# A change to a kernel

A Trainium2 kernel in raw Bass. Each change is traced through the code before it is run; then its result is given, and at the end why.

## The inputs

From the reference program:

~~~python
D_MODEL = 1024
BATCH = 1
SEQ = 1024
DEPTH = 2
GRID_W = 64
CTX_LEN = 256
HEAD_DIM = 64
ROPE_THETA = 10000.0
EPS = 1e-6
ATTN_SCALE = HEAD_DIM ** -0.5
Q_BLOCK = 128
ATT_WIDTH = D_MODEL // 2
ATT_HEADS = ATT_WIDTH // HEAD_DIM
ATT_KV_HEADS = ATT_HEADS // 4
ATT_GROUP = ATT_HEADS // ATT_KV_HEADS
ATT_KV_WIDTH = ATT_KV_HEADS * HEAD_DIM
POOL_WINDOWS = (2, 4, 8, 16)
POOL_WIDTH = D_MODEL // 4
POOL_GROUP_DIM = POOL_WIDTH // len(POOL_WINDOWS)
NA_WIDTH = D_MODEL // 4
NA_HEADS = NA_WIDTH // HEAD_DIM
NA_KH_MAX = 8
NA_KW = 16
MIX_WIDTH = ATT_WIDTH + POOL_WIDTH + NA_WIDTH
IN_SPLITS = (ATT_WIDTH, ATT_KV_WIDTH, ATT_KV_WIDTH, ATT_WIDTH,
             POOL_WIDTH, POOL_WIDTH,
             NA_WIDTH, NA_WIDTH, NA_WIDTH, NA_WIDTH)
IN_OFFSETS = tuple(int(o) for o in np.cumsum((0,) + IN_SPLITS))
IN_WIDTH = IN_OFFSETS[-1]
SPLIT_POINTS = IN_OFFSETS[1:-1]
DEPTH_2 = 1
CHUNK = 64
PLE_DIM = 256
FOX_HEADS = 8
FOX_HEAD_DIM = 64
RWKV_HEADS = 8
DECAY_LORA = 64
def setup_inputs(seed=0):
    out = dict(first_inputs(seed))
    for name, value in second_inputs(seed + 1).items():
        if name != "x":
            out[name + "_2"] = value
    return out
def setup_inputs(seed=0):
    import zlib
    import numpy as np
    out = dict(_drawn_inputs(seed))
    spreads = {}
    factors = {'att_q_gain': 8.0,
     'att_k_gain': 8.0,
     'pool_scale': 3.705,
     'na_q_gain': 8.0,
     'na_k_gain': 8.0,
     'na_rpb': 8.0,
     'k_k_2': 3.84,
     'gn_g_2': 4.255,
     'gn_b_2': 22.029,
     'g_ple_2': 200.0,
     'g_ffn_2': 3.304,
     'conv_b_2': 3.218,
     'p_2': 8.0,
     'w_ple_gate_2': 8.0,
     'w_ple_up_2': 8.0}
    for name, (base, spread) in spreads.items():
        noise = np.random.default_rng([zlib.crc32(name.encode()), seed]).standard_normal(out[name].shape)
        drawn = base * np.exp(spread * noise) if base else spread * noise
        out[name] = __import__('jax').numpy.asarray(drawn.astype(out[name].dtype))
    for name, factor in factors.items():
        out[name] = (out[name] * factor).astype(out[name].dtype)
    return out
~~~

## The kernel

This version passes the check below. Parts that the changes do not touch are left out, as marked.

~~~python
from contextlib import ExitStack
import concourse.bass as bass
import numpy as np
from concourse import mybir
ACT = mybir.ActivationFunctionType
ALU = mybir.AluOpType
AX_X = mybir.AxisListType.X
F32 = mybir.dt.float32
F32R = mybir.dt.float32r
P = 128
D = 1024
KD = D // P
SEQ = 1024
CTX = 256
TOK = SEQ + CTX
HD = 64
# ... lines 17 to 28 left out
CHUNK = 64
D_FF = 2816
FF_TILES = D_FF // P
FOX_TILES = 4
C_LOW = 32
R_TILES = 4
R_ALL = 3 * R_TILES + 2
R_HEADS = 2 * R_TILES
N_CHUNKS = SEQ // CHUNK
LEVELS = 6
GN_EPS = 64e-5
DECAY_RATE = float(np.exp(-0.5))
def constants():
# ... lines 42 to 67 left out
    i, tt = np.arange(P)[:, None] % CHUNK, np.arange(CHUNK)[None]
# ... lines 69 to 94 left out
class Counter:
    def __init__(self, eng, sem):
        self.eng, self.sem, self.n = eng, sem, 0
    def done(self, ins):
        self.n = self.n + 1
        ins.then_inc(self.sem, 1)
        self.eng.wait_ge(self.sem, self.n)
class Program:
    def __init__(self, nc, ins, out, stack):
        self.nc, self.ins, self.out, self.stack = nc, ins, out, stack
        self.acc = stack.enter_context(nc.psum_tensor("acc", [P, 2, 3 * BANK], F32))
        self.aux = stack.enter_context(nc.psum_tensor("aux", [P, 2, BANK], F32))
# ... lines 107 to 115 left out
    def pair(self, st, name, shape, side="left"):
        return (self.sbuf(st, name + "_hi", shape, F32R, side), self.sbuf(st, name + "_lo", shape, F32R, side))
    def sem(self, name):
        self.names += 1
        self.semaphores.append(self.nc.alloc_semaphore(f"{name}_{self.names}"))
        return self.semaphores[-1]
# ... lines 122 to 141 left out
    def __init__(self, pg, st, nk, ahead=None):
# ... lines 143 to 155 left out
    def __init__(self, pg, st, nk, tiles, raw=None, side="left", extra=()):
        self.pg, self.tiles, self.extra = pg, tiles, extra
# ... lines 158 to 211 left out
    for b, halves in ((0, (w.half_loaded, w.loaded[0])), (1, (w.loaded[1],))):
# ... lines 213 to 234 left out
def multiply(pg, pe, w, rhs, acc, chunks, nk, acc_ready, acc_free, n, turns=1, maker=None, beside=None):
# ... lines 236 to 297 left out
def gemm_store(pg, w_of, n, rhs, z, chunks, nk=KD, func=None, loads=()):
# ... lines 299 to 328 left out
def gemm_residual(pg, cn, w_of, n, rhs, x, parts, nk, store=None, squares=None, maker_in=None, beside_in=None, x_source=None, ahead=None, following=None, late=False):
# ... lines 330 to 459 left out
        self.pg, self.cn, self.x, self.h, self.gain, self.u, self.rstd_all = pg, cn, x, h, gain, u, rstd_all
# ... lines 461 to 473 left out
        nc, pg = self.pg.nc, self.pg
# ... lines 475 to 480 left out
        nc, pg = self.pg.nc, self.pg
# ... lines 482 to 507 left out
def part_tiles(pg, tiles, dst, loads=()):
# ... lines 509 to 530 left out
def head_norm(pg, cn, jobs, width, rope):
    nc, I = pg.nc, pg.ins
# ... lines 533 to 535 left out
    with ExitStack() as st:
# ... lines 537 to 544 left out
        rot_ready, rot_used, level_ready, done = pg.sem("rot_ready"), pg.sem("rot_used"), pg.sem("level_ready"), pg.sem("done")
        with nc.Block() as block:
# ... lines 547 to 589 left out
            def _(dve):
# ... lines 591 to 597 left out
                def turn(j):
                    z, gain = jobs[j]
                    dve.wait_ge(rot_ready, j + 1)
                    if j >= 1:
                        dve.wait_ge(done, j)
# ... lines 603 to 605 left out
                    nc.vector.tensor_tensor(z[:, 0:SEQ], level[:], turned[:], ALU.add).then_inc(done, 1)
# ... lines 607 to 613 left out
                if rope:
                    dve.wait_ge(done, n)
            if rope:
                @block.gpsimd
                def _(pool):
                    for j, (z, gain) in enumerate(jobs):
                        pool.wait_ge(normed, j + 1)
                        if j >= 1:
                            pool.wait_ge(done, j)
# ... lines 623 to 626 left out
def pair_attention(pg, cn, pairs, q_cols, totals, ring, first_idle, beside=None, mask=None, parts=None):
# ... lines 628 to 632 left out
    for p, pair in enumerate(pairs):
        first_exp.append(len(exps))
        for q0, qn, tiles in pair.blocks:
# ... lines 636 to 658 left out
    at = 2 * len(exps)
    for b in reversed(range(len(blocks))):
        first, last, p, q0, qn = blocks[b]
        at = min(at - 1, 2 * first - 3)
# ... lines 663 to 699 left out
    with ExitStack() as st:
# ... lines 701 to 724 left out
        halves = (slice(0, HD), slice(HD, P))
# ... lines 726 to 734 left out
        with nc.Block() as block:
# ... lines 736 to 827 left out
            def _(act):
                def prep(p, i):
                    pair, b, cols = pairs[p], p % 2, slice(0, pairs[p].q.shape[-1])
                    if i == 0 and p >= 2:
                        act.wait_ge(scored, first_exp[p - 1])
                    hh, rows = i // 2 % 2, halves[i // 2 % 2]
                    if p == 0 and i >= 2:
                        return
                    if i < 4:
                        dst = qs[rows, b, hh, cols] if i % 2 == 0 else q2[0:HD, b, hh, cols]
                        nc.scalar.copy(dst, pair.q[rows]).then_inc(q_rounded, 1)
                    else:
                        nc.scalar.copy(ks[halves[i % 2], b, hh, :], pair.k[rows]).then_inc(k_rounded, 1)
                def copy_row(b):
                    first, last, p, q0, qn = blocks[b]
                    act.wait_ge(row_made, b + 1)
                    nc.scalar.copy(q2[HD:HD + 1, p % 2, :, q0:q0 + qn], pg.aux[0:1, :, 0:qn]).then_inc(row_copied, 1)
# ... lines 845 to 875 left out
            def _(dve):
                def first_copies():
                    pair, cols, rows = pairs[0], slice(0, pairs[0].q.shape[-1]), halves[1]
                    for hh in range(2 if own_keys else 0):
                        for half in range(2):
                            nc.vector.tensor_copy(ks[halves[half], 0, hh, :], pair.k[halves[hh]]).then_inc(first_copied, 1)
                    nc.vector.tensor_copy(qs[rows, 0, 1, cols], pair.q[rows]).then_inc(first_copied, 1)
                    nc.vector.tensor_copy(q2[0:HD, 0, 1, cols], pair.q[rows]).then_inc(first_copied, 1)
                def part_pair(p, hh):
                    pair, b, cols, rows, other = pairs[p], p % 2, slice(0, pairs[p].q.shape[-1]), halves[hh], halves[1 - hh]
# ... lines 886 to 889 left out
                    nc.vector.tensor_tensor(qs[other, b, hh, cols], pair.q[rows], full(qs[rows, b, hh, cols]), ALU.subtract).then_inc(q_parted, 1)
                    if own_keys:
# ... lines 892 to 895 left out
                        nc.vector.tensor_tensor(k2[0:HD, b, hh, :], pair.k[rows], full(ks[rows, b, hh, :]), ALU.subtract).then_inc(k_parted, 1)
# ... lines 897 to 947 left out
            def _(pool):
                pool_rounded, pool_parted = pg.sem("pool_rounded"), pg.sem("pool_parted")
                n_parted = 0
                if own_keys:
                    pool.wait_ge(first_copied, 6)
                    nc.gpsimd.memset(full(k2[HD:HD + 1]), 1.0).then_inc(ones_made, 1)
                    pool.wait_ge(ones_made, 1)
                for e in sorted(pool_adds):
# ... lines 956 to 973 left out
                    for b in part_after.get(e, ()):
# ... lines 975 to 977 left out
                        nc.gpsimd.tensor_tensor(hi, out, pg.ones[:].to_broadcast([P, qn]), ALU.mult).then_inc(pool_rounded, 1)
# ... lines 979 to 982 left out
def attention_operands(pg, cn, l, mix, na, v_tok, k_twice, k_rest, table, inner, gates_in):
    nc, I = pg.nc, pg.ins
# ... lines 985 to 996 left out
    with ExitStack() as st:
# ... lines 998 to 1007 left out
        with nc.Block() as block:
# ... lines 1009 to 1062 left out
            def _(act):
                for i in range(2):
                    for half in range(2):
# ... lines 1066 to 1068 left out
                        nc.scalar.copy(k_twice[half * HD:(half + 1) * HD, i, :], k[i * HD:(i + 1) * HD]).then_inc(rounded, 1)
# ... lines 1070 to 1077 left out
            def _(dve):
                across = lambda m: m[:].unsqueeze(1).to_broadcast([P, NA_SLOTS, GRID_W])
                nc.vector.memset(full(k_rest[HD:HD + 1]), 1.0).then_inc(rest_cleared, 1)
# ... lines 1081 to 1100 left out
def neighbour_attention(pg, cn, units, v_of, pooling_in, ahead):
    nc = pg.nc
    n = len(units)
    rows = (slice(0, HD), slice(HD, P))
    groups, by_dve, by_act, before = [], [], [], [0]
    for i, (p, qb, pieces, bias, tiles) in enumerate(units):
# ... lines 1107 to 1113 left out
    with ExitStack() as st:
# ... lines 1115 to 1117 left out
        ctx_max, neg_max, sums, inv_sums = (pg.sbuf(st, k, [P, 2, 2]) for k in ("ctx_max", "neg_max", "sums", "inv_sums"))
# ... lines 1119 to 1132 left out
        with nc.Block() as block:
# ... lines 1134 to 1182 left out
            def _(dve):
                step = Counter(dve, own)
# ... lines 1185 to 1271 left out
class Modulation:
    def __init__(self, pg, cn, rows, l, mod, given, groups, slots, banks):
        self.pg, self.cn, self.rows, self.l, self.mod, self.groups, self.slots, self.banks = pg, cn, rows, l, mod, groups, slots, banks
# ... lines 1275 to 1284 left out
        tiles = self.pg.ins["w_mod"][self.l, first:first + 4].rearrange("t p k n -> p t k n")
# ... lines 1286 to 1296 left out
    def keep(self, act, i):
        act.wait_ge(self.acc_ready, i + 1)
        self.pg.nc.scalar.copy(self.rows[:, i, :], self.banks[i % 2][:, 0:P]).then_inc(self.copied, 1)
    def turn(self, pe, i):
        pe.wait_ge(self.copied, i + 1)
        self.pg.nc.tensor.transpose(self.banks[i % 2][:, P:2 * P], self.rows[:, i, :], self.cn["ident"][:]).then_inc(self.turned, 1)
# ... lines 1303 to 1308 left out
    def scales(self, dve, after):
        dve.wait_ge(self.added, after)
        step = Counter(dve, self.own)
# ... lines 1312 to 1315 left out
    nc, I = pg.nc, pg.ins
# ... lines 1317 to 1409 left out
class Pooling:
    def __init__(self, pg, st, l, z, out, parts):
        self.pg, self.l, self.z, self.out = pg, l, z, out
# ... lines 1413 to 1429 left out
    def sync(self, sp):
        I, l = self.pg.ins, self.l
# ... lines 1432 to 1434 left out
        for g in range(4):
            h = g % 2 * HD
            sp.dma_start(self.wts[h:h + HD, g // 2, h:h + HD], I["pool_w"][l, g]).then_inc(self.loaded, 16)
    def begin(self, pool):
        self.pg.nc.gpsimd.memset(self.wts[:], 0.0).then_inc(self.cleared, 1)
        self.step = Counter(pool, self.own)
    def advance(self, pool, first, last):
        g, z, step = self.pg.nc.gpsimd, self.z, self.step
        for kind, tile, i in self.plan[first:last]:
# ... lines 1444 to 1459 left out
            else:
# ... lines 1461 to 1465 left out
                else:
                    done = g.tensor_tensor(z[:, tile, s0:s0 + n], mid, z[:, tile, s0:s0 + n], ALU.subtract)
# ... lines 1468 to 1479 left out
def project(pg, cn, l, x, h, mix, na, pool_z, spare, square_parts, mod, gain_x, gain_c, gates_dram, weights, opened):
    nc, I = pg.nc, pg.ins
    last = l == DEPTH - 1
    narrow = MAIN if last else BOTH
    tiles = [(t, mix[:, t], narrow if t < 4 else BOTH) for t in range(6)]
# ... lines 1485 to 1506 left out
        at = s - n_first
# ... lines 1508 to 1528 left out
    with ExitStack() as st:
# ... lines 1530 to 1552 left out
        with nc.Block() as block:
            @block.sync
            def _(sp):
# ... lines 1556 to 1560 left out
                for i, g in enumerate(("att_q_gain", "att_k_gain", "na_q_gain", "na_k_gain")):
                    for half in range(2):
                        sp.dma_start(gains[half * HD:(half + 1) * HD, i:i + 1], I[g][l]).then_inc(small, 16)
# ... lines 1564 to 1735 left out
        self.pg, self.tiles, self.h, self.gates_dram, self.loads = pg, tiles, dst, gates_dram, loads
# ... lines 1737 to 1781 left out
def first_block(pg, cn, x_dram, arena, square_parts, after):
    nc, I = pg.nc, pg.ins
    gates_dram = nc.dram_tensor("mixer_gates", (P, KD, TOK), F32, kind="Internal").ap()
    with ExitStack() as both:
# ... lines 1786 to 1792 left out
        at = 14 * TOK
# ... lines 1794 to 1802 left out
        def next_in(st):
            rows = arena[:, 3 * TOK:3 * TOK + 6 * P].rearrange("p (g n) -> p g n", n=P)
# ... lines 1805 to 1849 left out
        pair_attention(pg, cn, [query_pair(p) for p in range(4)], SEQ + q_ctx * P, [by_head(5), total[:]], 4, 12 if last else 4, by_head(4))
# ... lines 1851 to 2038 left out
def forgetting_attention(pg, cn, q, k, v_tok, c_parts, minus_c, minus_row, causal, parts):
    n_tiles = SEQ // P
    with ExitStack() as st:
        total = pg.sbuf(st, "total", [P, 2, BANK])
        def forgetting_pair(p):
# ... lines 2044 to 2054 left out
            return Pair(q[:, p, :], maxima, blocks, lambda t, hh: v_tok[:, t, (2 * p + hh) * HD:(2 * p + hh + 1) * HD], k=k[:, p, :],
                        bias=lambda t, hh: minus_c[:, t, 2 * p + hh:2 * p + hh + 1])
        pair_attention(pg, cn, [forgetting_pair(p) for p in range(FOX_TILES)], SEQ,
                       [k[:, 0, :].rearrange("p (h n) -> p h n", h=2), total[:]], 3, 24, mask=causal[:, 1, :], parts=parts)
def branches(pg, cn, x, x_store, ahead, names, cols, ops, tail, end_decay, minus_c, drams):
    nc, I = pg.nc, pg.ins
    gates_dram, qk_dram, v_dram, c_dram, bonus_dram = drams
    H = 2 * FOX_TILES
# ... lines 2063 to 2120 left out
    with ExitStack() as st:
        hi, lo = pg.pair(st, "h", [P, KD, SEQ])
        raw_w = pg.sbuf(st, "weights", [P, 2, KD, P])
        pairs = [(ahead.hi, ahead.lo), pg.pair(st, "weights", [P, 2, KD, P])]
        w_hi, w_lo = pairs[1]
        ones = pg.ones[:].to_broadcast([P, KD * P]).rearrange("p (k n) -> p k n", n=P)
# ... lines 2127 to 2129 left out
        bonus, rstd_of = tail[:, 0:BANK], [tail[:, b * BANK:(b + 1) * BANK] for b in (1, 2)]
# ... lines 2131 to 2133 left out
        w_forget = tail[:, 3 * BANK:3 * BANK + KD * H].rearrange("p (k h) -> p k h", h=H)
        keep_mu, gains = (tail[:, 3 * BANK + at:3 * BANK + at + n_cols] for at, n_cols in ((KD * H, R_ALL), (KD * H + R_ALL, 2)))
        forget_bias = tail[0:H, 3 * BANK + KD * H + R_ALL + 2:3 * BANK + KD * H + R_ALL + 3]
        forget_hi, forget_lo = pg.pair(st, "w_forget", [P, KD, H])
# ... lines 2138 to 2170 left out
        small_loads += [(gains[half * HD:(half + 1) * HD, i:i + 1], I[g][0]) for half in range(2) for i, g in enumerate(("g_qnorm_2", "g_knorm_2"))]
        small_loads += [(w_forget, I["w_forget"]), (forget_bias, I["b_f_2"])]
        late_loads = [(low_up[half * HD:(half + 1) * HD, :], I[name][0]) for half, name in enumerate(("w_decay_up_2", "w_aaa_up_2"))]
        late_loads += [(running, I["c_running"][:, 0:BANK])]
        n_small = 16 * len(small_loads)
        with nc.Block() as block:
# ... lines 2177 to 2247 left out
            def _(pe):
                def norm():
# ... lines 2250 to 2263 left out
                    for c in range(2):
# ... lines 2265 to 2267 left out
                        if c == 0:
                            pe.wait_ge(x_inverted, 1)
                            for h in range(2):
                                for t in range(BANK // P):
                                    mm = nc.tensor.matmul(pg.aux[:, h, t * P:(t + 1) * P], pg.rstd[:, 4 * h + t:4 * h + t + 1].to_broadcast([P, P]),
                                                          cn["ident"][:], start=True, stop=True)
                                mm.then_inc(x_spread, 1)
                for kind, i in order:
# ... lines 2276 to 2301 left out
                    elif kind == "low":
# ... lines 2303 to 2309 left out
                        for b in range(2):
                            rows = slice(b * HD, (b + 1) * HD)
                            mm = nc.tensor.matmul(extra[b], low_up[rows, p * P:(p + 1) * P], part(3 * R_TILES, half)[rows], start=True, stop=True)
# ... lines 2313 to 2342 left out
            def _(act):
                step = Counter(act, act_step)
# ... lines 2345 to 2354 left out
                for kind, i in order:
# ... lines 2356 to 2388 left out
                    elif kind == "squash":
# ... lines 2390 to 2392 left out
                        if region == 3 * R_TILES:
                            nc.scalar.activation(part(region, c)[0:HD], part(region, c)[0:HD], ACT.Tanh).then_inc(squashed, 1)
# ... lines 2395 to 2411 left out
                    elif kind == "decay":
                        act.wait_ge(ksum_ready, i + 1)
                        nc.scalar.activation(sq, pg.aux[:, 0, :], ACT.Sqrt, scale=float(HD)).then_inc(krms_ready, 1)
# ... lines 2415 to 2421 left out
                    elif kind == "forget":
# ... lines 2423 to 2429 left out
                        step.n = 2
                        step.done(nc.scalar.activation(soft, logit, ACT.Abs))
                        step.done(nc.scalar.activation(soft, soft, ACT.Exp, scale=-1.0))
# ... lines 2433 to 2438 left out
            def _(dve):
                step = Counter(dve, own)
                tt, stt = nc.vector.tensor_tensor, nc.vector.scalar_tensor_tensor
                def keep(i):
# ... lines 2443 to 2458 left out
                    tt(dst, pg.acc[:, j % 2, c * BANK:(c + 1) * BANK], rstd_of[c], ALU.mult).then_inc(kept, 1)
                def norm():
# ... lines 2461 to 2471 left out
                    tt(forget_lo[:], w_forget, full(forget_hi[:]), ALU.subtract).then_inc(forget_parted, 1)
                for kind, i in order:
# ... lines 2474 to 2495 left out
                    elif kind == "rates":
# ... lines 2497 to 2503 left out
                        tt(sig, total, sig, ALU.subtract).then_inc(total_ready, 1)
                    elif kind == "decay":
# ... lines 2506 to 2509 left out
                        step.done(nc.vector.tensor_scalar(sq, sq, 1e-12, None, ALU.max))
                        step.done(nc.vector.reciprocal(sq, sq))
# ... lines 2512 to 2515 left out
                        step.done(nc.vector.tensor_scalar(total, rate, -1.0, col("k_a_2"), ALU.add, ALU.mult))
                        step.done(stt(k, total, 1.0, k, ALU.add, ALU.mult))
# ... lines 2518 to 2520 left out
                        nc.vector.tensor_copy(end_decay[:, p, half * 8:half * 8 + 8], cur[:, CHUNK - 1::CHUNK]).then_inc(a_done, 1)
# ... lines 2522 to 2527 left out
                    elif kind == "bonus":
                        p, half = divmod(i, 2)
                        dve.wait_ge(rksum_ready, i + 1)
                        stt(bonus, pg.aux[:, 1, :], float(HD), part(2 * R_TILES + p, half), ALU.mult, ALU.mult).then_inc(bonus_ready, 1)
                    elif kind == "forget":
                        dve.wait_ge(scaled, 4 * n_prep)
                        for c in range(2):
                            dve.wait_ge(logits_made, c + 1)
                            tt(logit[:, c * BANK:(c + 1) * BANK], extra[c][0:H], rstd_of[c][0:H], ALU.mult).then_inc(logit_scaled, 1)
                        dve.wait_ge(logs_ready, 1)
                        step.done(stt(logit, logit, 0.0, soft, ALU.min, ALU.subtract))
# ... lines 2539 to 2543 left out
def rwkv_scan(pg, cn, ops, end_decay, tail):
    nc, I = pg.nc, pg.ins
    H, n_tiles, pairs = R_HEADS, SEQ // P, R_TILES
    z, a_in, b_in = ops[:, 0:R_ALL], ops[:, R_ALL:R_ALL + R_TILES], ops[:, R_ALL + R_TILES:]
    BY_B, BY_K, TURN, FIRST, LAST = range(5)
    inner_steps = [BY_B, BY_K, TURN, FIRST]
# ... lines 2550 to 2553 left out
    at = {s: i for i, s in enumerate(inner_steps)}
    def evictions(s):
        if s in (BY_B, BY_K):
# ... lines 2557 to 2563 left out
    for t0 in range(0, n_tiles + 2, 2):
# ... lines 2565 to 2568 left out
        done, begun = 0, 0
        for s in inner_steps:
            for t in (t0, t0 + 1):
                order.append((t, s, None))
                begun += 1
                while done < len(outer_steps) and (done + 1) * 2 * Q <= begun * len(outer_steps):
                    order.append(outer_steps[done])
                    done += 1
    inner_at, used_after, evicted = {}, {}, [0, 0]
    for t, s, _ in order:
        if s is not None:
            inner_at[t, s] = len(inner_at)
            evicted = [a + b for a, b in zip(evicted, evictions(s))]
            used_after[t, s] = evicted
    pool_order = [(t, j) for t0 in range(0, n_tiles, 2) for j in range(LEVELS) for t in (t0, t0 + 1)]
    level_count = {step: i + 1 for i, step in enumerate(pool_order)}
    with ExitStack() as st:
        n_masks = (5 + LEVELS) * CHUNK
        masks = tail[:, 0:n_masks].rearrange("p (m n) -> p m n", n=CHUNK)
        eye, below = masks[:, 2, :], tail[:, (3 + LEVELS) * CHUNK:n_masks]
        by_b, by_k = (pg.sbuf(st, k, [P, 4, 2, H, CHUNK]) for k in ("by_b", "by_k"))
        levels_t = pg.sbuf(st, "level_t", [P, 2, 2, H, CHUNK])
        invs, turned = pg.sbuf(st, "inverse", [P, 2, pairs, 2, CHUNK]), pg.sbuf(st, "g_and_inverse_t", [P, 2, 2, H, CHUNK])
# ... lines 2592 to 2598 stand in the diff
        ps_u = pg.aux[:, :, pairs * CHUNK:2 * pairs * CHUNK]
        ps_y = [pg.acc[:, b, 2 * BANK:2 * BANK + pairs * CHUNK].rearrange("p (a n) -> p a n", n=CHUNK) for b in range(2)]
        loaded, made = pg.sem("masks_loaded"), pg.sem("inner_made")
        used_by_dve, used_by_act = pg.sem("used_by_dve"), pg.sem("used_by_act")
        level_t_ready = pg.sem("level_t_ready")
        x_ready, x_copied, u_ready, u_copied = pg.sem("x_ready"), pg.sem("x_copied"), pg.sem("u_ready"), pg.sem("u_copied")
        sum_ready, state_ready, y_ready, y_copied = pg.sem("sum_ready"), pg.sem("state_ready"), pg.sem("y_ready"), pg.sem("y_copied")
        sum_begun, own = pg.sem("sum_begun"), pg.sem("dve_step")
        halves = (slice(0, CHUNK), slice(CHUNK, P))
        def wait_used(eng, t, s):
            by_dve, by_act = used_after[t, s]
            eng.wait_ge(used_by_dve, by_dve)
            if by_act:
                eng.wait_ge(used_by_act, by_act)
        with nc.Block() as block:
            @block.sync
            def _(sp):
                sp.dma_start(masks, I["c_scan"]).then_inc(loaded, 16)
            @block.tensor
            def _(pe):
                def by_feature(out, lhs, t):
                    for p in range(pairs):
                        for odd in range(2):
                            for ci in range(2):
                                tokens = slice(t * P + ci * CHUNK, t * P + (ci + 1) * CHUNK)
                                mm = nc.tensor.matmul(out[halves[ci], odd, :, p * CHUNK:(p + 1) * CHUNK], lhs[halves[odd], p, tokens],
                                                      ops[halves[odd], p:R_ALL + p + 1:R_ALL, tokens], start=True, stop=True)
                    return mm
                def turn(out, first, of):
                    for p in range(pairs):
                        c0 = first + p % 2 * P
                        mm = nc.tensor.transpose(out[:, p // 2 * BANK + c0:p // 2 * BANK + c0 + P], of(p), cn["ident"][:])
                    return mm
                def inner(t, s):
# ... lines 2633 to 2642 left out
                    elif s == BY_K:
# ... lines 2644 to 2649 left out
                    elif s == FIRST:
# ... lines 2651 to 2653 left out
                        for odd in range(2):
                            mm = nc.tensor.matmul(out[:, odd, 0], below, flat(level_t[:, 0, odd * pairs:(odd + 1) * pairs, :]), start=True, stop=True)
# ... lines 2656 to 2658 left out
                    elif s[0] == "n":
                        for p in range(pairs):
                            for odd in range(2):
                                for ci in range(2):
                                    mm = nc.tensor.matmul(out[halves[ci], odd, 0, p * CHUNK:(p + 1) * CHUNK], inv_t[halves[odd], 2 * p + ci, :],
                                                          g_sb[halves[odd], ci * pairs + p, :], start=True, stop=True)
                    else:
                        j = s[1]
                        turn(dst, 2 * P, both_heads)
                        pe.wait_ge(level_t_ready, level_count[t, j])
                        for p in range(pairs):
                            for ci in range(2):
                                for odd in range(2):
                                    mm = nc.tensor.matmul(out[halves[odd], ci, 0, p * CHUNK:(p + 1) * CHUNK], level_t[halves[ci], j % 2, odd * pairs + p, :],
                                                          inv[halves[ci], p, odd, :], start=True, stop=True)
                    mm.then_inc(made, 1)
                def outer(t, ci, s):
                    n, b, rows = 2 * t + ci, t % 4, halves[ci]
                    pair = lambda ap, p: ap[:, p, n * CHUNK:(n + 1) * CHUNK]
                    both = [(p, odd) for p in range(pairs) for odd in range(2)]
                    column = lambda p, odd: slice((2 * p + odd) * HD, (2 * p + odd + 1) * HD)
# ... lines 2680 to 2711 stand in the diff
                        pe.wait_ge(sum_begun, n + 1)
                        wait_used(pe, t, LAST)
                        for p, odd in both:
                            mm = nc.tensor.matmul(ps_u[rows, odd, p * CHUNK:(p + 1) * CHUNK], whole_t[halves[odd], b, p, ci, :],
                                                  x_sb[halves[odd], p, :], start=False, stop=True, skip_group_check=True)
                        mm.then_inc(u_ready, 1)
                    else:
                        pe.wait_ge(u_copied, n + 1)
                        wait_used(pe, t, BY_B)
                        for p, odd in both:
                            mm = nc.tensor.matmul(ps_s[halves[odd], p, :], tok[rows, b, 0, column(p, odd)], u_sb[rows, odd * pairs + p, :],
                                                  start=False, stop=True, skip_group_check=True)
                        mm.then_inc(sum_ready, 1)
                        for p, odd in both:
                            mm = nc.tensor.matmul(ps_y[n % 2][halves[odd], p, :], u_sb[rows, odd * pairs + p, :], by_b[rows, b, 0, odd * pairs + p, :],
                                                  start=False, stop=True, skip_group_check=True)
                        mm.then_inc(y_ready, 1)
                for t, s_in, s_out in order:
                    if s_in is not None:
                        inner(t, s_in)
# ... lines 2732 to 2734 left out
            def _(dve):
                step = Counter(dve, own)
                tt = nc.vector.tensor_tensor
                nc.vector.memset(state, 0.0).then_inc(state_ready, 1)
                dve.wait_ge(loaded, 16)
                last_column = invs[:].rearrange("p c a b n -> p (c a b) n")[:, :, CHUNK - 1:]
                step.done(nc.vector.tensor_copy(last_column, eye[:, CHUNK - 1:].unsqueeze(1).to_broadcast([P, 4 * pairs, 1])))
                def inner(t, s):
                    c, b = t % 2, t % 4
                    out = half_banks[c]
                    by_head = out[:, :, 0].rearrange("p b (a n) -> p b a n", n=CHUNK)
# ... lines 2746 to 2749 left out
                    if s in (BY_B, BY_K):
                        if t >= 4 and s == BY_B:
                            dve.wait_ge(y_ready, 2 * (t - 3))
                        dst = (by_b, by_k)[s == BY_K]
                        for odd in range(2):
                            tt(dst[:, b, :, odd * pairs:(odd + 1) * pairs, :], out[:, odd].rearrange("p w (a n) -> p w a n", n=CHUNK),
                               masks[:, 0:2].unsqueeze(2).to_broadcast([P, 2, pairs, CHUNK]), ALU.mult).then_inc(used_by_dve, 1)
                    elif s == FIRST:
                        tt(inv[:, :, :, 0:CHUNK - 1], eye[:, 0:CHUNK - 1].unsqueeze(1).unsqueeze(1).to_broadcast([P, 2, pairs, CHUNK - 1]),
                           by_head[:, :, :, 1:], ALU.add).then_inc(used_by_dve, 1)
                    elif s == LAST:
                        nc.vector.tensor_copy(flat(whole_t[:, b, 2:4].rearrange("p a b n -> p (a b) n")), out[:, 1, 0]).then_inc(used_by_dve, 1)
                        nc.vector.tensor_copy(tok[:, b, 2, 2 * P:], out[:, 1, 1]).then_inc(used_by_dve, 1)
                    elif s[0] == "n":
                        tt(inv, inv, by_head, ALU.add).then_inc(used_by_dve, 1)
                    else:
                        nc.vector.tensor_copy(turned[:, c, :, pairs:, :].rearrange("p w h n -> p w (h n)"), out[:, 1]).then_inc(used_by_dve, 1)
                def outer(t, ci, s):
                    n = 2 * t + ci
                    if s == 3:
# ... lines 2770 to 2779 stand in the diff
                    else:
                        inner(t, s_in)
            @block.scalar
            def _(act):
                def inner(t, s):
                    c, b = t % 2, t % 4
                    out = half_banks[c]
                    if evictions(s)[1] == 0:
                        return
                    act.wait_ge(made, inner_at[t, s] + 1)
                    if s == TURN:
                        if t >= 4:
                            act.wait_ge(y_ready, 2 * (t - 3))
                        for i in range(2):
                            nc.scalar.copy(tok[:, b, i, :], region[c][:, i * BANK:(i + 1) * BANK]).then_inc(used_by_act, 1)
                    elif s == LAST:
                        nc.scalar.copy(flat(whole_t[:, b, 0:2].rearrange("p a b n -> p (a b) n")), out[:, 0, 0]).then_inc(used_by_act, 1)
                        nc.scalar.copy(tok[:, b, 2, 0:2 * P], out[:, 0, 1]).then_inc(used_by_act, 1)
                    else:
                        nc.scalar.copy(turned[:, c, :, 0:pairs, :].rearrange("p w h n -> p w (h n)"), out[:, 0]).then_inc(used_by_act, 1)
                def outer(t, ci, s):
                    n, rows = 2 * t + ci, halves[ci]
                    if s == 0:
                        act.wait_ge(x_ready, n + 1)
                        nc.scalar.copy(x_sb[:], ps_x).then_inc(x_copied, 1)
                    elif s == 2:
                        act.wait_ge(u_ready, n + 1)
                        nc.scalar.copy(u_sb[rows].rearrange("p (b a) n -> p b (a n)", b=2), ps_u[rows]).then_inc(u_copied, 1)
                    elif s == 3:
                        act.wait_ge(y_ready, n + 1)
                        nc.scalar.copy(a_in[:, :, n * CHUNK:(n + 1) * CHUNK], ps_y[n % 2]).then_inc(y_copied, 1)
# ... lines 2811 to 2815 left out
                act.wait_ge(y_copied, N_CHUNKS)
            @block.gpsimd
            def _(pool):
                pool.wait_ge(loaded, 16)
                for t, j in pool_order:
# ... lines 2821 to 2825 left out
                    nc.gpsimd.tensor_tensor(levels_t[:, t % 2, j % 2], by_b[:, t % 4, 1], masks[:, 3 + j, :].unsqueeze(1).to_broadcast([P, H, CHUNK]),
                                            ALU.mult).then_inc(level_t_ready, 1)
def rwkv_finish(pg, cn, z, cols, y, bonus_dram, parts, loads, minus_row, causal, c_parts):
    nc, I = pg.nc, pg.ins
    hi, lo = parts
    per_tile = SEQ // P
    with ExitStack() as st:
        w = pg.sbuf(st, "w_gate_up", [P, R_TILES * P])
        sq, rows, masks = z[:, 0:2], z[:, 2], z[:, 3, 0:2 * P].rearrange("p (a n) -> p a n", n=P)
# ... lines 2835 to 2837 left out
        loads = loads + [(rows, I["c_minus_row"]), (masks, I["c_causal"])]
# ... lines 2839 to 2842 left out
        scaled, with_bonus, done = pg.sem("scaled"), pg.sem("with_bonus"), pg.sem("tile_done")
# ... lines 2844 to 2846 left out
        with nc.Block() as block:
# ... lines 2848 to 2856 left out
            def _(pool):
# ... lines 2858 to 2863 left out
                nc.gpsimd.tensor_copy(minus_row[:], rows).then_inc(rounded, 1)
# ... lines 2865 to 2867 left out
            def _(pe):
# ... lines 2869 to 2880 left out
                def gate(p):
                    if p >= 1:
                        pe.wait_ge(done, p)
# ... lines 2884 to 2887 left out
                def spread_rstd(p):
                    if p >= 2:
                        pe.wait_ge(scaled, p - 1)
                    for t in range(per_tile):
                        for hh in range(2):
                            one = rstd[:, p * per_tile + t, hh:hh + 1].to_broadcast([P, HD])
                            mm = nc.tensor.matmul(pg.acc[hh * HD:(hh + 1) * HD, p % 2, t * P:(t + 1) * P], one, cn["ident"][:], start=True, stop=True)
# ... lines 2895 to 2910 left out
            def _(act):
# ... lines 2912 to 2919 left out
                for p in range(R_TILES):
                    act.wait_ge(done, p + 1)
                    nc.scalar.copy(hi[:, p, :], bonus[:, p, :]).then_inc(y_rounded, 1)
            @block.vector
            def _(dve):
                tt, stt = nc.vector.tensor_tensor, nc.vector.scalar_tensor_tensor
                nc.vector.memset(eps[:], GN_EPS).then_inc(eps_made, 1)
                def low(p):
                    dve.wait_ge(y_rounded, p + 1)
                    tt(lo[:, p, :], bonus[:, p, :], full(hi[:, p, :]), ALU.subtract).then_inc(y_parted, 1)
                for p in range(R_TILES):
                    dve.wait_ge(mean_ready, p + 1)
                    tt(y[:, p, :], y[:, p, :], pg.acc[:, p % 2, 0:SEQ], ALU.subtract).then_inc(centred, 1)
                dve.wait_ge(rounded, 2)
                tt(c_parts[C_LOW:C_LOW + 2 * FOX_TILES], c_sum, full(c_parts[0:2 * FOX_TILES]), ALU.subtract).then_inc(c_parted, 1)
# ... lines 2935 to 2938 left out
                for p in range(R_TILES):
# ... lines 2940 to 2946 left out
                    tt(bonus[:, p, :], bonus[:, p, :], flat(pg.aux[:]), ALU.mult).then_inc(done, 1)
# ... lines 2948 to 2954 left out
SEVEN = len(LEFT)
HALF = KD // 2
class SevenWeights:
    def __init__(self, pg, hi, lo, sums, raws, first_made, n_clear):
        self.pg, self.hi, self.lo, self.sums, self.raws, self.first_made, self.n_clear = pg, hi, lo, sums, raws, first_made, n_clear
# ... lines 2960 to 2975 left out
    def add(self, pool, i):
        tt = self.pg.nc.gpsimd.tensor_tensor
# ... lines 2978 to 2983 left out
        tt(s1, a21, a22, ALU.add).then_inc(self.summed, 1)
        pool.wait_ge(self.summed, 4 * i + 1)
        tt(s2, s1, a11, ALU.subtract).then_inc(self.summed, 1)
        tt(s3, a11, a21, ALU.subtract).then_inc(self.summed, 1)
        pool.wait_ge(self.summed, 4 * i + 2)
        tt(s4, a12, s2, ALU.subtract).then_inc(self.summed, 1)
# ... lines 2990 to 3002 left out
class SevenNorm:
    def __init__(self, pg, cn, x, operands, gain, kept_sum, first_made):
        self.pg, self.cn, self.x, self.gain, self.kept_sum, self.first_made = pg, cn, x, gain, kept_sum, first_made
# ... lines 3006 to 3009 left out
        self.sums = [RIGHT.index(name) for name in ("T2", "T1", "T3", "T4")]
        self.added_as = {"T1": 1, "T2": 2, "T3": 3, "T4": 4}
    def halves(self, part, k):
# ... lines 3013 to 3019 left out
    def tensor(self, pe):
        nc, pg = self.pg.nc, self.pg
        for c in range(2):
            for t in range(BANK // P):
                mm = nc.tensor.matmul(pg.aux[:, c, t * P:(t + 1) * P], pg.rstd[:, 4 * c + t:4 * c + t + 1].to_broadcast([P, P]),
# ... lines 3025 to 3031 left out
    def scalar(self, act):
        for k in range(KD):
            act.wait_ge(self.scaled, k + 1)
            self.pg.nc.scalar.copy(self.halves(self.hi, k), self.tile(k)).then_inc(self.rounded, 1)
# ... lines 3036 to 3041 left out
    def gpsimd(self, pool):
        for k in range(1, KD, 2):
            pool.wait_ge(self.rounded, k + 1)
            self.pg.nc.gpsimd.tensor_tensor(self.halves(self.lo, k), self.tile(k), full(self.halves(self.hi, k)), ALU.subtract).then_inc(self.odd_parted, 1)
    def vector(self, dve):
        nc, pg = self.pg.nc, self.pg
        dve.wait_ge(self.spread, 2)
        for k in range(KD):
            tile = self.x[:, k, :]
            nc.vector.scalar_tensor_tensor(tile, tile, self.gain(k), flat(pg.aux[:]), ALU.mult, ALU.mult).then_inc(self.scaled, 1)
            if k % 2:
                dve.wait_ge(self.rounded, k)
                nc.vector.tensor_tensor(self.halves(self.lo, k - 1), self.tile(k - 1), full(self.halves(self.hi, k - 1)), ALU.subtract).then_inc(self.even_parted, 1)
# ... lines 3055 to 3058 left out
    def sums_by_vector(self, dve):
        tt = self.pg.nc.vector.tensor_tensor
# ... lines 3061 to 3064 left out
        tt(t1, b12, b11, ALU.subtract).then_inc(self.added, 1)
        dve.wait_ge(self.added, 1)
        tt(t2, b22, t1, ALU.subtract).then_inc(self.added, 1)
        tt(t3, b22, b12, ALU.subtract).then_inc(self.added, 1)
        dve.wait_ge(self.added, 3)
        dve.wait_ge(self.odd_parted, HALF // 2)
        tt(self.kept_sum, b21, t2, ALU.subtract).then_inc(self.added, 1)
# ... lines 3072 to 3074 left out
class SevenSums:
    def __init__(self, pg, made, banks, held):
        self.pg, self.made, self.banks = pg, made, banks
# ... lines 3078 to 3089 left out
    def step(self, dve, i, o, dst):
        tt = self.pg.nc.vector.tensor_tensor
        done = (SEVEN - 1) * i + o - 1
        dve.wait_ge(self.made, SEVEN * i + o + 1)
        bank = self.banks[o]
        if o == 1:
            dve.wait_ge(self.first_kept, i + 1)
            op = tt(self.level, self.first, bank, ALU.add)
        elif o == 2:
            op = tt(dst[0], self.first, bank, ALU.add)
        elif o == 3:
            dve.wait_ge(self.bank_free, (SEVEN - 1) * i + 1)
            op = tt(self.other, self.level, bank, ALU.add)
        elif o == 4:
            dve.wait_ge(self.bank_free, done)
            tt(dst[3], self.other, bank, ALU.add)
            op = tt(self.level, self.level, bank, ALU.add)
        elif o == 5:
            op = tt(dst[1], self.other, bank, ALU.add)
        else:
            dve.wait_ge(self.bank_free, (SEVEN - 1) * i + 4)
            op = tt(dst[2], self.level, bank, ALU.add)
        op.then_inc(self.bank_free, 1)
def feed_forward(pg, cn, x, x_dram, g_dram, gain):
    nc, I = pg.nc, pg.ins
# ... lines 3115 to 3117 left out
    n_up, tail = FF_TILES, parts[-1][0]
    n_pairs = n_up - 1
    final = n_pairs - 1
    with ExitStack() as st:
# ... lines 3122 to 3124 left out
        operands = (operand_hi, operand_lo)
# ... lines 3126 to 3128 left out
        sums = pg.sbuf(st, "weight_sums", [P, 4, HALF, P])
        raw_w = pg.sbuf(st, "weights", [P, 2, KD, P])
        held = pg.sbuf(st, "held", [P, 3, BANK])
        more = [pg.sbuf(st, "more", [P, SEQ]) for _ in range(2)]
# ... lines 3133 to 3148 left out
        ones = pg.ones[:].to_broadcast([P, KD * P]).rearrange("p (k n) -> p k n", n=P)
# ... lines 3150 to 3170 left out
        with nc.Block() as block:
# ... lines 3172 to 3371 left out
            def _(dve):
# ... lines 3373 to 3398 left out
                for i in range(n_pairs):
                    for o in range(1, SEVEN):
                        post.step(dve, i, o, dst)
# ... lines 3402 to 3407 left out
                for q, (p0, n, t) in enumerate(jobs):
# ... lines 3409 to 3414 left out
                    if p0 == tail and t >= 2:
# ... lines 3416 to 3420 left out
def second_block(pg, cn, x_dram, names, cols, minus_c, end_decay, arena, hold, started):
    nc, I = pg.nc, pg.ins
# ... lines 3423 to 3425 left out
    pg.c_dram = dram("forget_sums_spill", (2 * FOX_TILES, SEQ))
    with ExitStack() as st:
        gain = lambda name: (lambda k: cols[name][:, k:k + 1])
        with ExitStack() as join:
            with ExitStack() as mix:
                with ExitStack() as attended:
                    ops = arena[:, 0:(R_ALL + 2 * R_TILES) * SEQ].rearrange("p (t n) -> p t n", n=SEQ)
                    x = arena[:, KD * TOK:2 * KD * TOK].rearrange("p (t n) -> p t n", n=TOK)[:, :, 0:SEQ]
                    branches(pg, cn, x, x_dram, started[0], names, cols, ops, arena[:, (R_ALL + 2 * R_TILES) * SEQ:], end_decay, minus_c, (gates_dram, qk_dram, v_dram, pg.c_dram, bonus_dram))
                    pg.end_section()
                    started[1].close()
                    z, a_in = ops[:, 0:R_ALL], ops[:, R_ALL:R_ALL + R_TILES]
                    rwkv_scan(pg, cn, ops, end_decay, arena[:, (R_ALL + 2 * R_TILES) * SEQ:])
                    y_rwkv = pg.pair(mix, "y_rwkv", [P, R_TILES, SEQ], side="right")
# ... lines 3440 to 3471 left out
def build(nc, ins, out):
    with ExitStack() as stack:
        pg = Program(nc, ins, out, stack)
        cn = {"ident": pg.sbuf(stack, "ident", [P, P])}
        cn["mean"] = pg.sbuf(stack, "mean", [P, 1])
        pg.dense = pg.sbuf(stack, "dense", [P, P])
        cn["eps"] = pg.sbuf(stack, "eps", [P, 1])
        pg.ones = pg.sbuf(stack, "ones", [P, 1])
# ... lines 3480 to 3485 left out
        minus_c, end_decay = pg.sbuf(stack, "minus_c", [P, SEQ // P, 2 * FOX_TILES]), pg.sbuf(stack, "end_decay", [P, R_TILES, N_CHUNKS])
        pg.rstd = pg.sbuf(stack, "rstd_by_token", [P, TOK // P])
# ... lines 3488 to 3513 left out
        after = lambda raw: Ahead(pg, begun, KD, weight_tiles(ins["w_fox"], 2 * FOX_TILES * P), raw, "right", [(cols["g_mix_2"][:], ins["g_mix_2"])])
# ... lines 3515 to 3551 left out
def kernel(**inputs):
# ... lines 3553 to 3565 left out
    ins = {name: nc.dram_tensor(f"in_{name}", a.shape, mybir.dt.from_np(a.dtype), kind="ExternalInput").ap()
# ... lines 3567 to 3571 left out
~~~

## The check

Each version is built for the chip and then run in the instruction-level simulator with its race detector on. The run must end, and the outputs must be finite and agree with the reference within bounds. A version can fail by a data race, a semaphore race, a deadlock, NaN or inf, wrong values, a read of memory that it has not written, or a refusal by the build. The simulator fills memory that was never written with NaN and refuses most reads of bytes that still belong to an earlier tile.

## Change 1, to the kernel above

~~~diff
--- before.py
+++ after.py
@@ -2592,7 +2592,7 @@
         whole_t = pg.sbuf(st, "whole_inverse_t", [P, 4, pairs, 2, CHUNK])
         tok = pg.sbuf(st, "token_major", [P, 4, 3, R_TILES * P])
         x_sb = pg.sbuf(st, "x", [P, pairs, CHUNK])
-        u_sb, state = (tail[:, n_masks + c:n_masks + c + 512].rearrange("p (h n) -> p h n", n=n) for c, n in ((0, CHUNK), (512, P)))
+        u_sb, state = (tail[:, n_masks + c:n_masks + c + w].rearrange("p (h n) -> p h n", n=CHUNK) for c, w in ((0, 512), (512, pairs * HD)))
         region = [pg.acc[:, b, 0:2 * BANK] for b in range(2)]
         half_banks = [r.rearrange("p (b w n) -> p b w n", b=2, w=2) for r in region]
         ps_x, ps_s = (pg.aux[:, b, 0:pairs * CHUNK].rearrange("p (a n) -> p a n", n=CHUNK) for b in range(2))
@@ -2680,32 +2680,32 @@
                     if t >= n_tiles - 2 and s != 1 and (n, s) > (2 * (n_tiles - 2), 2):
                         keep_busy(pg, region[0], 3)
                     if s == 0:
-                        pe.wait_ge(state_ready, n + 1)
                         wait_used(pe, t, BY_K)
                         wait_used(pe, t, LAST)
                         if n >= 1:
                             pe.wait_ge(x_copied, n)
                             pe.wait_ge(u_copied, n)
                         for p, odd in both:
-                            nc.tensor.matmul(ps_x[halves[odd], p, :], pair(a_in, p), state[:, p, odd * HD:(odd + 1) * HD],
+                            nc.tensor.matmul(ps_x[halves[odd], p, :], by_k[rows, b, 1, odd * pairs + p, :], tok[rows, b, 2, column(p, odd)],
                                              start=(p == 0), stop=False, skip_group_check=True)
+                        if n >= 2:
+                            pe.wait_ge(y_copied, n - 1)
                         for p, odd in both:
-                            mm = nc.tensor.matmul(ps_x[halves[odd], p, :], by_k[rows, b, 1, odd * pairs + p, :], tok[rows, b, 2, column(p, odd)],
+                            nc.tensor.matmul(ps_y[n % 2][halves[odd], p, :], tok[rows, b, 2, column(p, odd)], by_k[rows, b, 0, odd * pairs + p, :],
+                                             start=(p == 0), stop=False, skip_group_check=True)
+                        pe.wait_ge(state_ready, n + 1)
+                        for p, odd in both:
+                            mm = nc.tensor.matmul(ps_x[halves[odd], p, :], pair(a_in, p)[halves[odd]], state[halves[odd], p, :],
                                                   start=False, stop=True, skip_group_check=True)
                         mm.then_inc(x_ready, 1)
                     elif s == 1:
-                        wait_used(pe, t, BY_K)
                         wait_used(pe, t, TURN)
                         for p, odd in both:
                             mm = nc.tensor.matmul(ps_s[halves[odd], p, :], tok[rows, b, 1, column(p, odd)], tok[rows, b, 2, column(p, odd)],
                                                   start=(p == 0), stop=False, skip_group_check=True)
                         mm.then_inc(sum_begun, 1)
-                        if n >= 2:
-                            pe.wait_ge(y_copied, n - 1)
-                        for p in range(pairs):
-                            nc.tensor.matmul(ps_y[n % 2][:, p, :], state[:, p, :], pair(z, p), start=(p == 0), stop=False, skip_group_check=True)
                         for p, odd in both:
-                            nc.tensor.matmul(ps_y[n % 2][halves[odd], p, :], tok[rows, b, 2, column(p, odd)], by_k[rows, b, 0, odd * pairs + p, :],
+                            nc.tensor.matmul(ps_y[n % 2][halves[odd], p, :], state[halves[odd], p, :], pair(z, p)[halves[odd]],
                                              start=False, stop=False, skip_group_check=True)
                     elif s == 2:
                         pe.wait_ge(x_copied, n + 1)
@@ -2770,10 +2770,8 @@
                         dve.wait_ge(sum_ready, n + 1)
                         if n >= 1:
                             dve.wait_ge(state_ready, n + 1)
-                        for odd in range(2):
-                            block = state[halves[odd], :, odd * HD:(odd + 1) * HD]
-                            step.done(tt(block, block, ps_s[halves[odd]], ALU.add))
-                        tt(state, state, end_decay[:, :, n:n + 1].to_broadcast([P, R_TILES, P]), ALU.mult).then_inc(state_ready, 1)
+                        step.done(tt(state, state, ps_s, ALU.add))
+                        tt(state, state, end_decay[:, :, n:n + 1].to_broadcast([P, R_TILES, HD]), ALU.mult).then_inc(state_ready, 1)
                 for t, s_in, s_out in order:
                     if s_in is None:
                         outer(t, *s_out)
~~~

### Trace

1. The hunks in order.
- Hunk 1: `state` shrinks from `[P, 4, 128]` to `[P, 4, 64]`, at `tail` columns n_masks+512 to n_masks+768. `u_sb` stays `[P, 8, 64]`.
- Hunk 2, s == 0: the `by_k`/`tok` product now opens `ps_x` (aux bank 0). The `ps_y[n % 2]` group opens here too. `state_ready` is waited later, and the `a_in` by `state` product becomes eight matmuls with K=64.
- Hunk 2, s == 1: `wait_used(BY_K)` goes and the `y_copied` wait has moved to s == 0. `state` by `z` goes from four K=128 matmuls to eight K=64 ones with `start=False`.
- Hunk 3: the DVE adds all of `ps_s` in one instruction, then decays over `HD` columns.

2. Layout of `state`. Before, the block of head (p, odd) sat at rows `halves[odd]`, columns odd*64 to odd*64+64, and the remaining blocks stayed zero from the memset and the decay multiply. Now rows `halves[odd]` of `state[:, p, :]` hold that block. Is `a_in` by `state` unchanged? The removed half of the contraction multiplied zeros, so `pair(a_in, p)[halves[odd]]` (64 by 64) against `state[halves[odd], p, :]` gives the same 64 by 64 result. The y product likewise lands on `halves[odd]` with the same values. Both inputs of each matmul start at one partition, 0 or 64, which is legal.

3. DVE update. `ps_s` is `[P, 4, 64]` and `state` is `[P, 4, 64]`. Output rows of the s == 3 sum are `ps_s[halves[odd], p, :]`, which match. `end_decay[:, :, n:n+1]` spreads to `[P, 4, 64]`. One `step.done` replaces two, and its counter follows the calls, so the multiply still follows the add. One PSUM input is used. Values agree.

4. Counts of `state_ready`. The memset gives 1 and the update of chunk n gives n+2. PE at n=0 waits for 1, at n=7 for 8, at n=15 for 16. DVE at n waits for n+1, already reached. Does any `ps_s` write come before that wait? `ps_s` opens in s == 1, after the wait in s == 0 on the same queue. DVE may still read bank 1 while PE opens `ps_x` in bank 0 and `ps_y` in acc, so those are different banks.

5. Could the early `ps_x` opening destroy the previous `ps_u`? `ps_u` has columns 256 to 511 of both aux banks, and `start=True` clears bits of bank 0. PE waits `x_copied` n and `u_copied` n first, so ACT has finished reading both. With `both` starting (0,0), (0,1), the two starts clear quadrants 0-1 and then 2-3. At p=1..3 the bits are clear and the product overwrites. The later `state` matmuls find bits set and add. Accumulation is right.

6. `ps_y`. At n=2 PE waits `y_copied` 1, meaning chunk 0 has been taken from `ps_y[0]`; at n=15 it waits for 14. Can this lock? In the ACT code the y copy of n-2 comes before the u copy of n-1 for in-order outer steps, and PE has already waited `u_copied` n. No cycle appears. The new operands `tok[..., 2, ...]` and `by_k[..., 0, ...]` are covered by `wait_used(pe, t, LAST)` and `wait_used(pe, t, BY_K)` in s == 0. The wait removed from s == 1 is a repeat of that. The exact outer list is left out; the existing waits suggest s runs 0, 1, 2, 3 per chunk.

7. Overwrite of `state`. DVE writes it after `sum_ready` n+1. The PE reads in s == 0 and s == 1 are issued before the matmul that increments it, and the Trainium skill on TensorE says matmuls start and complete in program order. That closes this access.

8. Row tiles are the remaining point. The Trainium skill on PSUM says different row tiles may not access one PSUM bank at the same time, that software must order them, and that such writes into one bank and quadrant were measured to collide. Are there now different row tiles in one bank with no order between them?
- Take n=0, ci=0, `rows` = partitions 0-63. The last opening matmul (p=3, odd=1) reads rows 0-63, row tile 0, and writes bank 0, partitions 64-127.
- Then comes `pe.wait_ge(state_ready, 1)`, already met by the memset.
- Then (0,0): row tile 0, partitions 0-63. Then (0,1): `state[64:128]`, row tile 64, writing bank 0, partitions 64-127.
- The last two writers of partitions 64-127 use different row tiles, and the array may overlap them when row groups differ. The columns differ, 192-255 against 0-63, but the collision goes by bank and quadrant.

9. Does some wait order them? `state_ready` n+1 comes from the DVE update of chunk n-1, or the memset at n=0. It depends on no matmul of the present s == 0. No semaphore is incremented between the opening products and the `state` products. In-order completion does not stop two matmuls from running at once.

10. The same within the eight. (0,0) uses row tile 0 and (0,1) row tile 64, both into aux bank 0, though in different quadrants. For `ps_y[0]`, s == 0 opens with row tile ci, and s == 1 alternates row tiles 0 and 64. At ci=1 the s == 1 `ps_s` and `ps_y` run likewise: `tok[64:128]` opens `ps_y`, then `state[0:64]` writes partitions 0-63 of that bank. The `sum_begun` increment there is not waited by PE until s == 2.

11. How did the old lines stand here? The old `state` products had K=128, taking every row group, so nothing in another row tile ran beside them. Elsewhere each row tile has its own bank: `ps_u[rows, odd, ...]` with `whole_t[halves[odd]]`, `by_feature` with `out[halves[ci], odd]`, and `extra[b]` with `low_up[rows]`. Where `ps_s` (row tile ci) and `ps_u` (row tile odd) share bank 1, PE waits on its own increment, `pe.wait_ge(sum_begun, n + 1)`. The new products have neither a separate bank nor such a wait.

12. Rest: space shrinks, shapes fit, and `keep_busy` writes `region[0]`, apart from the `ps_y` banks. No finite-value error or NaN source was found.

13. Weighing. Arithmetic, counts and bits hold. The unguarded change of row tile inside `ps_x` and `ps_y` is met at the first chunk and in every later one. The forecast is a PSUM bank conflict between two TensorE writes. Some doubt remains over whether the check sees overlap of row tiles.

Verdict before the run: it fails with a data race (chance of passing: 30 in 100).

### Result

The version failed with a data race.

~~~text
PsumBankConflict: PSUM bank conflict (core 0): PE WRITE(aux) and the earlier PE WRITE(aux) both use PSUM bank 6, partitions 64-95, and nothing orders them: the earlier instruction is PE instruction #10020 and engine PE is only synchronized with PE instructions through #9980. PSUM collision: two Tensor Engine matmuls from different row tiles (stationary operands at SBUF partitions 0 and 64, tiling mode 64x64) write the same PSUM bank quadrant (partitions 64-127 and 64-127) without ordering. The PE array runs different row tiles of one tiling mode concurrently; on trn2 this is NRT error 1004 (PSUM_COLLISION) at 4 or more fp32 columns per matmul and silently wrong sums at 1-2 columns.
Prior Instruction I-20768 :  PE Matmult out=[dt.float32@aux_set+65728:[[1024, 64], [1, 64]]] in=[dt.float32@token_major_463_set+1472:[[6144, 64], [1, 64]], dt.float32@by_k_458_set+960:[[4096, 64], [1, 64]]] start_tensor_calc=False stop_tensor_calc=False tile_size=(64, 64) tile_position=(0, 64) 
Current Instruction I-20779 :  PE Matmult out=[dt.float32@aux_set+65536:[[1024, 64], [1, 64]]] in=[dt.float32@arena_25_set+1596608:[[24576, 64], [1, 64]], dt.float32@arena_25_set+1587200:[[24576, 64], [1, 64]]] start_tensor_calc=False stop_tensor_calc=True tile_size=(64, 64) tile_position=(64, 64) 
~~~

## Trying a fix

Step 8 found it: I-20768 (tile_position (0, 64)) is the last `by_k`/`tok` opening, I-20779 ((64, 64)) the `state` product for p=0, odd=1, in bank 6, partitions 64-127. A PE wait after both openings must order them, covering `ps_y` in s == 1 too.

~~~diff
--- before.py
+++ after.py
@@ -2604,5 +2604,5 @@
         x_ready, x_copied, u_ready, u_copied = pg.sem("x_ready"), pg.sem("x_copied"), pg.sem("u_ready"), pg.sem("u_copied")
         sum_ready, state_ready, y_ready, y_copied = pg.sem("sum_ready"), pg.sem("state_ready"), pg.sem("y_ready"), pg.sem("y_copied")
-        sum_begun, own = pg.sem("sum_begun"), pg.sem("dve_step")
+        sum_begun, own, opened = pg.sem("sum_begun"), pg.sem("dve_step"), pg.sem("opened")
         halves = (slice(0, CHUNK), slice(CHUNK, P))
         def wait_used(eng, t, s):
@@ -2692,6 +2692,8 @@
                             pe.wait_ge(y_copied, n - 1)
                         for p, odd in both:
-                            nc.tensor.matmul(ps_y[n % 2][halves[odd], p, :], tok[rows, b, 2, column(p, odd)], by_k[rows, b, 0, odd * pairs + p, :],
-                                             start=(p == 0), stop=False, skip_group_check=True)
+                            mm = nc.tensor.matmul(ps_y[n % 2][halves[odd], p, :], tok[rows, b, 2, column(p, odd)], by_k[rows, b, 0, odd * pairs + p, :],
+                                                  start=(p == 0), stop=False, skip_group_check=True)
+                        mm.then_inc(opened, 1)
+                        pe.wait_ge(opened, n + 1)
                         pe.wait_ge(state_ready, n + 1)
                         for p, odd in both:
~~~

The last `ps_y` opening completes after all sixteen openings, so the wait for `opened` at n + 1 orders them before the `state` products of s == 0 and s == 1. The s == 3 writes already follow `u_copied`. The count rises once per chunk, each rise after the previous wait. Left are one more semaphore and row tiles 0 and 64 in different quadrants of one bank, which the message's quadrant wording suggests is accepted. Chance of passing: 87 in 100.

The patched version passed the check.

The run confirms that the `opened` wait removes the reported conflict; the `ps_y` place showed no message of its own, and the patched version was not run on a chip. The patch cures the fault and adds slightly more order than needed: the `ps_x` `state` products also wait for the `ps_y` openings. The try rests on the outer order, in lines left out, which must run the chunks in turn and s from 0 to 3 within each. The "must" in the cause is too strong, since a separate wait at each place would do.

## Why change 1 failed

The rule comes from the message and the PSUM page: unordered matmuls from different row tiles of one tiling mode must not write one bank and quadrant. The old `state` products contracted over all 128 partitions and so used every row group, and the other `ps_x` and `ps_y` writes of a chunk all read `rows`, one row tile; that protected these lines. A chip could be harmed: both sources give an error at 4 or more columns, and these matmuls have 64. The patched version still alternates row tiles in one bank across different quadrants. The check accepts that, but it remains open on a chip: the guide quoted on the PSUM page keeps row tiles apart by the whole bank, while the measured collision was within one quadrant.

The trace in hindsight. Steps 8 and 9 decided it: the row tile changes inside one bank and quadrant with no completion wait.

Step 8 is false in one place. After the last opening it says "Then comes `pe.wait_ge(state_ready, 1)`", but the eight `ps_y` opening matmuls stand between. They order nothing.

Step 10 is loose where it speaks of `ps_y[0]` and then of ci=1: since n = 2 * t + ci, ci=1 uses `ps_y[1]`, and `tok[64:128]` opens it in s == 0, not in s == 1. The conflict it describes stands in that bank. Its "likewise" is false for `ps_s`: the s == 1 matmuls into `ps_s` all read `rows`, a single row tile.

Step 6 rested on the left-out outer order. Step 11 cited `extra[b]`, whose definition is left out. Its "Elsewhere each row tile has its own bank" also misses aux bank 0, which `ps_x` (row tile ci) and `ps_u[rows, 0]` (row tile 0) share; the `x_copied` and `u_copied` waits order those.

The result settles the doubt in step 13 whether the check sees row tiles overlap. Step 10's second place, `ps_y`, is closed in the patched version by the same `opened` wait.

To carry over. When a K=128 matmul into a shared accumulation bank is split into K=64 halves, list the row tile of each neighbouring write to the same bank. Where the row tile changes within a quadrant between matmuls of one tiling mode, require a semaphore wait that implies the earlier matmul has completed, whether the increment is on it or on a later matmul, or an explicit drain, or give each row tile its own bank.
